# A change to a kernel

A Trainium2 kernel in raw Bass. Each change is traced through the code before it is run; then its result is given, and at the end why.

## The inputs

From the reference program:

~~~python
D_MODEL = 1024
BATCH = 1
SEQ = 512
DEPTH = 1
POOL_WINDOWS = (2, 4, 8, 16)
POOL_GROUPS = len(POOL_WINDOWS)
POOL_WIDTH = D_MODEL // 2
POOL_GW = POOL_WIDTH // POOL_GROUPS
N_HEADS = 16
HEAD_DIM = 64
N_KV_GROUPS = 2
HPG = N_HEADS // N_KV_GROUPS
NSA_WIDTH = N_HEADS * HEAD_DIM
KV_WIDTH = N_KV_GROUPS * HEAD_DIM
CMP_LEN = 32
CMP_STRIDE = 16
CMP_HIDDEN = 256
SEL_BLOCK = 64
N_SEL = 16
WINDOW = 512
Q_BLOCK = 64
SEL_BONUS = 1e4
NEG_INF = -1e30
ROPE_THETA = 10000.0
D_FF = 4 * D_MODEL
RMS_EPS = 1e-6
IN_SIZES = (POOL_WIDTH, NSA_WIDTH, KV_WIDTH, KV_WIDTH, KV_WIDTH, KV_WIDTH, KV_WIDTH, KV_WIDTH, 3 * N_HEADS, 2 * D_MODEL)
N_IN = sum(IN_SIZES)
IN_SPLITS = tuple(int(v) for v in np.cumsum(IN_SIZES)[:-1])
N_FOX_HEADS = 8
N_SB_HEADS = 8
FOX_WIDTH = N_FOX_HEADS * HEAD_DIM
SB_WIDTH = N_SB_HEADS * HEAD_DIM
N_GROUPS = 4
EXPERTS_PER_GROUP = 4
N_EXPERTS = N_GROUPS * EXPERTS_PER_GROUP
TOP_K_EXPERTS = 2
D_FF_EXPERT = D_MODEL // 2
Q_BLOCK_2 = 128
N_MOD = 6
def setup_inputs(seed=0):
    out = dict(first_inputs(seed))
    for name, value in second_inputs(seed + 1).items():
        if name != "x":
            out[name + "_2"] = value
    return out
def setup_inputs(seed=0):
    import zlib
    import numpy as np
    out = dict(_drawn_inputs(seed))
    spreads = {}
    factors = {'pe_k': 8.0,
     'pe_v': 2.815,
     'ada_b_2': 3.143,
     'norm1_g_2': 8.0,
     'b_forget_2': 8.0,
     'norm2_g_2': 4.841,
     'router_group_b_2': 64.0,
     'router_expert_b_2': 8.0,
     'final_g_2': 7.649}
    for name, (base, spread) in spreads.items():
        noise = np.random.default_rng([zlib.crc32(name.encode()), seed]).standard_normal(out[name].shape)
        drawn = base * np.exp(spread * noise) if base else spread * noise
        out[name] = jnp.asarray(drawn.astype(out[name].dtype))
    for name, factor in factors.items():
        out[name] = (out[name] * factor).astype(out[name].dtype)
    return out
~~~

## The kernel

This version passes the check below. Parts that the changes do not touch are left out, as marked.

~~~python
from contextlib import ExitStack
import numpy as np
import concourse.bass as bass
from concourse import mybir
F32 = mybir.dt.float32
F32R = mybir.dt.float32r
BF16 = mybir.dt.bfloat16
I32 = mybir.dt.int32
U32 = mybir.dt.uint32
ALU = mybir.AluOpType
ACT = mybir.ActivationFunctionType
AX = mybir.AxisListType.X
S = 512
# ... lines 14 to 16 left out
NRAW = 5
# ... lines 18 to 27 left out
VG_MIX, VG_MLP, VG_FIN, V_PS, VG1, VG2, V_C, V_BF = 0, 8, 16, 24, 28, 36, 44, 52
# ... lines 29 to 31 left out
    def up(self, *keys):
        self.n += self.step
        for k in keys:
            self.at[k] = self.n
        return self.sem, self.step
# ... lines 37 to 53 left out
class Psum:
# ... lines 55 to 58 left out
        self.ring, self.last = {}, [None] * 8
    def take(self, key, banks):
        self.ring[banks] = self.ring.get(banks, 0) + 1
        i = banks[self.ring[banks] % len(banks)]
        self.bank[key], self.prev[key] = i, self.last[i]
        self.last[i] = key
        return self.aps[i]
    def __getitem__(self, key):
        return self.aps[self.bank[key]]
def flat(a):
    return a.rearrange("p a b -> p (a b)")
def hif(ap):
    return ap.bitcast(F32)
def make_plan(t):
    plan = []
    def whole(name, kind="split"):
        plan.extend((name, u, kind) for u in range(t[name].shape[0]))
# ... lines 76 to 90 left out
    ada = 0
# ... lines 92 to 117 left out
def build_program(nc, t, ctx):
# ... lines 119 to 127 left out
    RAW = sb("RAW", [128, NRAW, 1024])
    X = sb("X", [128, 8, S])
    M = sb("M", [128, 8, S])
    PB = sb("PB", [128, 2, 1280])
    TB = sb("TB", [128, 3, 1280])
    PC = sb("PC", [128, 4, S])
    TAB = sb("TAB", [128, 2, S])
    VV = sb("VV", [128, 2, S])
    TMP = sb("TMP", [128, 4, S])
    identf = sb("identf", [128, 128])
    rotT = sb("rotT", [128, 128])
    onesf = sb("onesf", [128, 128])
# ... lines 140 to 147 left out
    vecs = sb("vecs", [128, 64])
    modt = sb("modt", [128, 48])
    gsc = sb("gsc", [128, 32])
    small = sb("small", [128, 64])
# ... lines 152 to 162 left out
    ps = Psum([ctx.enter_context(nc.psum_tensor(f"ps{i}", [128, 512], F32))[:, :] for i in range(8)])
    P = mark("pe_done")
    HI = mark("act_weights_hi")
    A = mark("act_done")
    LOV = mark("dve_weights_lo")
    V = mark("dve_done")
    LOP = mark("pool_weights_lo")
    G = mark("pool_done")
# ... lines 171 to 177 stand in the diff
    YS = [mark(f"unit_rows_stored{i}", 16) for i in range(2)]
    XE = [mark(f"extra_rows_landed{i}", 16) for i in range(2)]
    YE = [mark(f"extra_rows_stored{i}", 16) for i in range(2)]
    GAT = [mark(f"token_rows_landed{i}", 16) for i in range(4)]
    OUT = mark("out_stored", 16)
    EXTRA = mark("extra_units_over")
    plan, moe0, always = make_plan(t)
    IDX = {(name, u): n for n, (name, u, _) in enumerate(plan)}
    raws = [RAW[:, i, :] for i in range(NRAW)] + [RAW2[:, i, :] for i in range(8)]
    raws += [flat(M[:, 2 * j:2 * j + 2, :]) for j in range(4)] + [flat(PC[:, 2:4, :]), TB[:, 2, 0:1024]]
    NWIDE = NRAW + 14
    wide = [NWIDE - 1, NWIDE - 2] + list(range(NRAW, NRAW + 8)) + [(moe0 + i) % NRAW for i in range(NRAW)]
    wide += list(range(NRAW + 8, NWIDE - 2))
    LANDED = [mark(f"raw_landed{i}", 16) for i in range(NWIDE)]
    slot, raw_prev, held = {}, {}, {}
    spl, spl_prev, sheld, lo_by = {}, {}, {}, {}
    for n, (name, u, kind) in enumerate(plan):
        r = slot[n] = n % NRAW if n < moe0 else wide[(n - moe0) % NWIDE]
        raw_prev[n], held[r] = held.get(r), n
        if kind == "split":
# ... lines 198 to 202 left out
    LOADS, SPLITS = [[] for _ in plan], [[] for _ in plan]
    nl, nsp = 2, 2
    for n in range(len(plan)):
        end = always if n < always else len(plan)
# ... lines 207 to 210 left out
        while nsp <= min(n + NSPL - 1, end - 1):
            if plan[nsp][2] == "split":
# ... lines 213 to 218 left out
    def hi_half(act, n):
        act.wait_ge(*LANDED[slot[n]](n))
        if spl_prev[n] is not None:
            act.wait_ge(*P(("fed", spl_prev[n])))
        act.activation(RS[:, spl[n], 0, :], raws[slot[n]], ACT.Copy).then_inc(*HI.up(n))
    def lo_half(eng, n, mark):
        s = spl[n]
        eng.wait_ge(*HI(n))
        eng.tensor_tensor(RS[:, s, 1, :], raws[slot[n]], hif(RS[:, s, 0, :]), ALU.subtract).then_inc(*mark.up(n))
    def splits_act(act, n):
        for i in SPLITS[n]:
            hi_half(act, i)
    def splits_dve(dve, n):
        for i in SPLITS[n]:
            if lo_by[i] == "dve":
                lo_half(dve, i, LOV)
# ... lines 235 to 239 left out
    NR = small[:, 32:56]
    SQ2 = PB[:, 0, 0:512]
    Kz = M[:, :, :].rearrange("p (b g r) n -> p b g r n", b=2, g=2)
# ... lines 243 to 251 left out
    SCW = [PB[:, 1, 0:512], PB[:, 1, 512:1024]]
    gts = GTS.rearrange("p (i h b) -> p i h b", i=4, b=3)
    mcb = MCB.rearrange("p (i n) -> p i n", i=4)
# ... lines 255 to 261 stand in the diff
    VA = [VV[:, 0, :], VV[:, 1, :], TAB[:, 0, :], TAB[:, 1, :]]
    FB = [TMP[:, 0, :], TMP[:, 1, :]]
    ABT = TMP[:, :, :].rearrange("p a n -> p (a n)")[:, 0:1280]
    RW, RK, IO = flat(VBK[:, :, :])[:, 0:160], flat(KCZ[:, :, :])[:, 0:64], flat(VBK[:, :, :])[:, 160:288]
    G2, GF, G2B = flat(TAB[:, :, :]), flat(VV[:, :, :]), flat(TMP[:, 2:4, :])
# ... lines 267 to 273 left out
    GU = [PC[:, 0, :], PC[:, 1, :]]
    OB = [[flat(PC[:, 0:2, :]), flat(PC[:, 2:4, :])], [flat(TMP[:, 0:2, :]), flat(TMP[:, 2:4, :])],
          [PB[:, 0, 0:1024], PB[:, 1, 0:1024]], [TB[:, 0, 0:1024], TB[:, 1, 0:1024]]]
    GM_VECS = lambda base, k: vecs[:, base + k:base + k + 1]
    FIN = {i: [QKV[i - 1]] if i > 5 else [QKV[3], QKV[4]] if i == 5 else [QKV[i - 2]] for i in range(2, 15)}
    RB = (0, 1, 2, 3, 4, 5, 6)
# ... lines 280 to 288 left out
    def extra_units(eng, own, body):
# ... lines 290 to 292 left out
        before = [m.n for m in own]
# ... lines 294 to 297 left out
        with eng.Else():
            eng.nop()
            for m, n in zip(own, before):
                if m.n > n:
                    eng.sem_inc(m.sem, m.n - n)
    def tensor(pe):
        ps.restart()
        def take(key, banks=ALL8):
            b = ps.take(key, banks)
            if ps.prev[key] is not None:
                pe.wait_ge(*freed(ps.prev[key]))
            return b
        def dense(name, u, R, k0, K, ready=None, banks=ALL8):
# ... lines 311 to 313 left out
            for m in range(8 // K):
# ... lines 315 to 327 left out
                if m == 8 // K - 1:
                    last.then_inc(*P.up(key, ("fed", n)))
                else:
                    last.then_inc(*P.up(key))
        def dense_rows(name, R, banks, ready=None):
            for u in range(4):
# ... lines 334 to 336 left out
                for kk in range(2):
                    k = 2 * u + kk
                    wh, wl = (RS[:, s, x, kk * 512:kk * 512 + 512] for x in (0, 1))
                    for i in range(4):
# ... lines 341 to 347 left out
                        if k == 7 and i == 3:
                            last.then_inc(*P.up((name, i), ("fed", n)))
                        elif k == 7:
                            last.then_inc(*P.up((name, i)))
                        elif kk == 1 and i == 3:
                            last.then_inc(*P.up(("fed", n)))
# ... lines 354 to 357 left out
        def row_sums(key, acc, banks=ALL8):
# ... lines 359 to 362 left out
        def spread(key, j, banks=ALL8):
            b = take(key, banks)
            pe.wait_ge(*V(("dg", key)))
            pe.matmul(b[:, :], onesf[:, :], TMP[:, j, :], start=True, stop=True).then_inc(*P.up(key))
# ... lines 367 to 390 left out
        def compress_in():
            for kv in range(2):
                b = take(("ch", kv), B67)
                pe.wait_ge(*V(("cmp", kv)))
                for c in range(4):
                    n = IDX["w_c", kv * 4 + c]
                    pe.wait_ge(*LANDED[slot[n]](n))
# ... lines 398 to 401 left out
                    last.then_inc(*P.up(("fed", n), ("ch", kv)))
# ... lines 403 to 443 left out
        for i, u in enumerate(QKV):
            dense("w_qkv", u, RH, 0, 8, (lambda k: V(("h", k))) if i == 0 else None, RB6)
            if i == 1:
                pe.wait_ge(*LD["onesf"](0))
# ... lines 448 to 450 left out
                pe.wait_ge(*LD["identf"](0))
# ... lines 452 to 464 left out
        def attend(tag, N, head, needs, values, start, odd_bank):
# ... lines 466 to 481 left out
            for n in range(N + 3):
# ... lines 483 to 497 left out
                if 1 <= n <= N:
                    m = n - 1
                    for j in (0, 1, 3, 2):
# ... lines 501 to 503 left out
                        for ii in range(j, 4):
                            if j == 0:
                                pe.wait_ge(*V((tag + "pt", m, ii)))
                            last = pe.transpose(ps.aps[bi][:, o + 128 * (ii - j):o + 128 * (ii - j) + 128],
                                                PB[:, m % 2, OFF[ii] + 128 * j:OFF[ii] + 128 * j + 128],
                                                identf[:, :])
                        if j != 1:
                            last.then_inc(*P.up((tag + "tp", m, bi)))
        def nsa_start(m):
            if m % 4 == 0:
                pr = m // 4
                b = take(("o", pr), (7,))
                pe.wait_ge(*V("vbk"))
                pe.wait_ge(*A(("ev", ("cb", pr // 2))))
                pe.matmul(b[:, :], VBK[:, 2 * (pr // 4) + pr % 2, :], PC[:, pr // 2, :], start=True, stop=False,
                          skip_group_check=True)
# ... lines 520 to 532 left out
        def second_u(u):
            b = take(("yp", u))
            pe.wait_ge(*V(("uc", u)))
            pe.matmul(b[:, :], WP[:, 128 * u:128 * u + 128], UC, start=True, stop=True).then_inc(*P.up(("yp", u)))
        for m in range(8):
            if m >= 4:
                dense("w_u", m - 4, RH, 0, 8)
                if m == 4:
                    pe.wait_ge(*LD["wp"](0))
# ... lines 542 to 547 left out
        second_u(3)
        for m in range(8):
            dense("w_ga", m, RH, 0, 8)
            if m % 2 == 1:
# ... lines 552 to 573 stand in the diff
                if f == m == 0:
# ... lines 575 to 589 stand in the diff
        row_sums(("rms", 4), SQ2)
        spread(("rmsb", 4), 3)
        spread(("rmsb", 3), 2)
        for u in range(4):
# ... lines 594 to 598 left out
        def fox_start(m):
            if m % 2 == 0:
                take(("fo", m // 2), (7,))
# ... lines 602 to 604 left out
        attend("f", 8, lambda n: (QA[:, n // 2, :], M[:, n, :]),
# ... lines 606 to 612 left out
        def sb_scores(n):
            bs = [take(("z", n, x), (sets[n % 2][x],)) for x in range(3)]
            if n == 0:
                pe.wait_ge(*A(("ev", ("w2_kb", 3))))
            for j in (0, 1, 3, 2):
                x, o = SBP[j]
                w = 512 - 128 * j
                last = pe.matmul(bs[x][:, o:o + w], KB[:, n // 2, 128 * j:128 * j + 128], M[:, n, 128 * j:512],
                                 start=(o == 0), stop=False, skip_group_check=True)
            last.then_inc(*P.up(("z", n)))
        def sb_suffix(m):
            SPt = PB[:, m % 2, :]
            pe.wait_ge(*G(("mk", m)))
            for j in (0, 1, 3, 2):
# ... lines 627 to 629 left out
                pe.matmul(b[:, o:o + w], ntri[:, :], SPt[:, PACK[j]:PACK[j] + w], start=False, stop=False,
                          skip_group_check=True)
# ... lines 632 to 634 left out
                last = pe.matmul(b[:, o:o + 128], identb[:, :], maskt[:, :], start=False, stop=True,
                                 skip_group_check=True)
                if j != 1:
                    last.then_inc(*P.up(("su", m, x)))
        def sb_values(n):
            b = take(("so", n // 2), (6, 7))
            for j in range(4):
                for m in (n - 3, n - 2):
# ... lines 643 to 647 left out
                    last = pe.matmul(b[r0:r0 + 64, 128 * j:512], VA[j][:, 64 * m:64 * m + 64],
                                     TB[:, m % 3, PACK[j]:PACK[j] + 512 - 128 * j], start=(j == 0), stop=False,
                                     skip_group_check=True)
# ... lines 651 to 675 left out
        pe.wait_ge(*LD["rw"](0))
# ... lines 677 to 694 left out
        for ii in range(4):
            last = pe.matmul(b[:, 64:80], onesb[:, :], MB[:, 16 * ii:16 * ii + 16], start=False, stop=(ii == 3),
                             skip_group_check=True)
# ... lines 698 to 715 left out
        def up(u, name, bi):
            d = XH[u % 2]
            b = take((name, u), (bi,))
            for c in range(4):
                n = IDX[name, (u, c)]
                s = spl[n]
                pe.wait_ge(*HI(n))
                for kk in range(2):
                    k = 2 * c + kk
                    if k in (0, 4) and name == "w_gate":
                        pe.wait_ge(*V(("xh", u, k // 4)))
                    xh, xlo = (d[:, x, k // 4, 128 * (k % 4):128 * (k % 4) + 128] for x in (0, 1))
                    wh, wl = (RS[:, s, x, 512 * kk:512 * kk + 512] for x in (0, 1))
                    pe.matmul(b[:, :], xh, wh, start=(k == 0), stop=False)
                    pe.matmul(b[:, :], xlo, wh, start=False, stop=False)
                    if kk == 0:
                        pe.wait_ge(*lo(n))
                    last = pe.matmul(b[:, :], xh, wl, start=False, stop=(k == 7))
                last.then_inc(*P.up(("fed", n), (name, u)))
        def down(u):
# ... lines 736 to 738 left out
            for c in range(4):
# ... lines 740 to 752 left out
                last.then_inc(*P.up(("fed", n), ("dn", u, 1)))
# ... lines 754 to 774 left out
    def scalar(act):
# ... lines 776 to 780 left out
        def root(key, col, src=None):
            act.wait_ge(*P(key))
            act.activation(NR[:, col:col + 4], ps[key][:, 0:4], ACT.Sqrt, bias=small[:, 0:1], scale=1.0 / D).then_inc(
                *A.up(("ev", key)))
        act.dma_start(vecs[:, :], t["vecs"]).then_inc(*LD["vecs"].up(0))
        act.wait_ge(*LD["vecs"](0))
# ... lines 787 to 799 left out
        def cmp_front(Q):
            W = SCW[Q % 2]
            if Q == 0:
                act.wait_ge(*P(("fed", IDX["w_c", 7])))
# ... lines 804 to 882 left out
        act.dma_start(WP, t["w_pool"]).then_inc(*LD["wp"].up(0))
        act.dma_start(ICT, t["ict"]).then_inc(*LD["ict"].up(0))
# ... lines 885 to 887 left out
        def scaled_y(u):
            evict(("yp", u), PC[:, u, :], scale=GM_VECS(V_PS, u))
        for m in range(8):
            if m >= 4:
                splits_act(act, IDX["w_u", m - 4])
                if m > 4:
                    scaled_y(m - 5)
            splits_act(act, IDX["w_gb", m])
            sigmoid("w_gb", m)
            if m % 2 == 1:
                splits_act(act, IDX["w_nsa", m - 1])
                splits_act(act, IDX["w_nsa", m])
        scaled_y(3)
        act.wait_ge(*P(("fed", IDX["w_nsa", 7])))
        for u in range(4):
            act.wait_ge(*A(("ev", ("yp", u))))
            act.activation(RA[:, 0, u, :], PC[:, u, :], ACT.Copy).then_inc(*A.up(("yh", u)))
        def merged_hi(k, tag):
            act.wait_ge(*G((tag + "sum", k)))
            act.activation(RH[:, 0, k, :], M[:, k, :], ACT.Copy).then_inc(*A.up((tag, k)))
        for m in range(8):
            splits_act(act, IDX["w_ga", m])
            sigmoid("w_ga", m)
            if m == 7:
                act.wait_ge(*P(("fed", IDX["w_ga", 7])))
                for k in range(6):
                    merged_hi(k, "mg")
            if m % 2 == 1:
                splits_act(act, IDX["w_pp", m // 2])
        for k in (6, 7):
            merged_hi(k, "mg")
        for m in range(8):
            splits_act(act, IDX["w_out", m])
            act.wait_ge(*V(("ev", ("w_out", m))))
            if m == 0:
                square("sq2a", 0, RST)
                act.wait_ge(*P(("fed", IDX["w_pp", 3])))
            else:
                if m >= 3:
                    act.wait_ge(*(V(("sq2", m - 2)) if m - 2 == 7 else G(("sq2", m - 2))))
                elif m == 1:
# ... lines 929 to 945 stand in the diff
                if f == m == 0:
                    root(("rms", 2), 0)
                    evict(("rmsb", 2), RST)
                i = m % 2
                act.wait_ge(*P(("w_ff1", 8 * f + m)))
                if f == 0 and m < 2:
                    act.wait_ge(*V(("sq2", 7)))
                else:
                    act.wait_ge(*V(("ev", ("w_ff1", 8 * f + m - 2))))
                act.activation(TMP[:, i, :], ps["w_ff1", 8 * f + m], ACT.Relu).then_inc(*A.up(("relu", 8 * f + m)))
                act.wait_ge(*V(("ff", 8 * f + m)))
# ... lines 957 to 969 stand in the diff
                    act.wait_ge(*V(("ev", ("w_ff2", 24 + m))))
                    if m == 0:
                        act.wait_ge(*V(("ff", 31)))
# ... lines 973 to 986 stand in the diff
        for k in range(8):
            act.wait_ge(*V(("h2w", k)))
            act.activation(RH[:, 0, k, :], TMP[:, k % 4, :], ACT.Identity, bias=modt[:, k:k + 1]).then_inc(
                *A.up(("h2", k)))
        def fin_z(name, u, scale, free):
            act.wait_ge(*P((name, u)))
            if free is not None:
                act.wait_ge(*free)
# ... lines 995 to 1000 stand in the diff
        splits_act(act, IDX["w2_fa", 0])
        act.wait_ge(*V(("h2", 7)))
        evict(("w2_fa", 0), TMP[0:8, 0, :], ACT.Identity, slice(0, 8), bias=vecs[0:8, V_BF:V_BF + 1], also=["fy"])
# ... lines 1004 to 1008 left out
        act.activation(TMP[0:8, 1, :], TMP[0:8, 1, :], ACT.Ln, bias=small[0:8, 1:2]).then_inc(*A.up("fln"))
        act.wait_ge(*V("fscan"))
        act.dma_start(t["nf"], TMP[0:8, 3, :]).then_inc(*LD["nf"].up(0))
        for u in range(4):
            splits_act(act, IDX["w2_ka", u])
            fin_z("w2_ka", u, 1.0, V("kz2") if u == 0 else None)
        for u in range(4):
            splits_act(act, IDX["w2_va", u])
# ... lines 1017 to 1022 left out
        for u in range(4):
            splits_act(act, IDX["w2_qb", u])
            fin_z("w2_qb", u, 0.125, P(("fpv", 7)) if u == 0 else None)
        for u in range(4):
            splits_act(act, IDX["w2_kb", u])
            evict(("w2_kb", u), KB[:, u, :])
        def sb_logs(n):
# ... lines 1030 to 1039 left out
            act.activation(ABT, ABT, ACT.Ln, bias=small[:, 1:2]).then_inc(*A.up(("absln", n)))
# ... lines 1041 to 1061 left out
        def gate(name, m):
# ... lines 1063 to 1065 left out
            elif m >= 4:
                act.wait_ge(*G(("mg2sum", m - 4)))
            elif m == 0:
# ... lines 1069 to 1071 left out
        for m in range(0, 8, 2):
            for name in ("w2_ga", "w2_gb"):
                for mm in (m, m + 1):
                    splits_act(act, IDX[name, mm])
                    gate(name, mm)
                if name == "w2_ga":
                    splits_act(act, IDX["w2_fox", m // 2])
                else:
                    if m == 6:
                        act.wait_ge(*P(("fed", IDX["w2_gb", 7])))
                        for k in range(6):
                            merged_hi(k, "mg2")
                    splits_act(act, IDX["w2_sb", m // 2])
        act.dma_start(RW, t["rw"]).then_inc(*LD["rw"].up(0))
        act.dma_start(RK, t["rk"]).then_inc(*LD["rk"].up(0))
        act.dma_start(IO, t["io"]).then_inc(*LD["io"].up(0))
        for k in (6, 7):
            merged_hi(k, "mg2")
        one_row = lambda a: a.rearrange("(o n) -> o n", o=1).broadcast_to([128, 1024])
        for m in range(8):
            splits_act(act, IDX["w2_out", m])
# ... lines 1093 to 1095 left out
            else:
                if m >= 3:
                    act.wait_ge(*G(("sq5", m - 2)))
                elif m == 1:
                    act.wait_ge(*G(("mg2sum", 7)))
# ... lines 1101 to 1107 stand in the diff
        for k in range(8):
            act.wait_ge(*V(("htw", k)))
            act.activation(M[:, k, :], M[:, k, :], ACT.Identity, bias=modt[:, 24 + k:25 + k]).then_inc(*A.up(("ht", k)))
        evict("logits", TMP[0:20, 0, :], ACT.Identity, slice(0, 20), bias=vecs[0:20, V_BF + 1:V_BF + 2])
# ... lines 1112 to 1117 left out
        def load_x(u):
# ... lines 1119 to 1121 left out
            elif u < 16 or u >= 18:
# ... lines 1123 to 1133 left out
        def tiles(name, u):
            for c in range(4):
                splits_act(act, IDX[name, (u, c)])
# ... lines 1137 to 1165 left out
        act.activation(small[:, 24:25], small[:, 1:2], ACT.Sqrt).then_inc(*A.up("root0"))
        def normed(i):
            act.wait_ge(*V(("q3", i)))
            act.activation(OB[i][0], OB[i][0], ACT.Copy, scale=small[:, 16 + i:17 + i]).then_inc(*A.up(("q4", i)))
        for i in range(4):
            act.wait_ge(*V(("y2", i)))
            act.activation(OB[i][1], OB[i][0], ACT.Square, accum_out=small[:, 16 + i:17 + i]).then_inc(*A.up(("q1", i)))
# ... lines 1173 to 1177 left out
    def vector(dve):
        def tt(out, a, b, op, *keys):
            dve.tensor_tensor(out, a, b, op).then_inc(*V.up(*keys))
        def after(*keys):
            for k in keys:
                dve.wait_ge(*V(k))
# ... lines 1184 to 1190 left out
        dve.memset(small[:, 0:1], EPS).then_inc(*V.up("eps"))
        dve.memset(small[:, 1:2], 1.0).then_inc(*V.up("const"))
# ... lines 1193 to 1226 left out
        def blocks(u):
# ... lines 1228 to 1241 left out
            for lp in range(16):
                o = FP[kv][:, lp * 62:lp * 62 + 62].rearrange("p (g n) -> p g n", g=2)
                dve.tensor_scalar(o, F2[:, :, 2 * lp:2 * lp + 481:16], PE2[:, kv * 16 + lp:kv * 16 + lp + 1], None,
                                  ALU.add).then_inc(*V.up(("cmp", kv)))
# ... lines 1246 to 1265 left out
        def compress_out():
            for kv in range(2):
# ... lines 1268 to 1275 left out
                if kv == 0:
                    dve.wait_ge(*P(("ck", 0)))
                    dve.tensor_copy(T0, ps["ck", 0][:, 0:62]).then_inc(*V.up(("ev", ("ck", 0))))
                    dve.wait_ge(*LD["ctb"](0))
# ... lines 1280 to 1327 left out
        for i, u in enumerate(QKV):
# ... lines 1329 to 1335 left out
            elif i == 1:
                row_root(("rms", 1))
                dve.wait_ge(*LD["identf"](0))
                after(("rr", ("rms", 1)))
                diagonal(("rmsb", 1), 0, 3)
                for h in range(2):
                    dve.memset(M[:, 4 * h:4 * h + 4, :], 0.0).then_inc(*V.up("kzero"))
# ... lines 1343 to 1415 left out
        def pooled(u):
# ... lines 1417 to 1429 left out
            if u == 0:
                dve.wait_ge(*LD["ict"](0))
# ... lines 1432 to 1435 left out
        for m in range(8):
# ... lines 1437 to 1439 left out
            splits_dve(dve, IDX["w_gb", m])
            scaled_gate("w_gb", m)
            if m % 2 == 1:
                for mm in (m - 1, m):
                    splits_dve(dve, IDX["w_nsa", mm])
                    merge_first(("w_nsa", mm), "w_gb", mm, "mg")
        for u in range(4):
            dve.wait_ge(*A(("yh", u)))
            tt(RA[:, 1, u, :], PC[:, u, :], hif(RA[:, 0, u, :]), ALU.subtract, ("ya", u))
        def merged_lo(k, tag):
            if k % 2 == 0:
                dve.wait_ge(*A((tag, k)))
                tt(RH[:, 1, k, :], M[:, k, :], hif(RH[:, 0, k, :]), ALU.subtract, (tag, k))
        for m in range(8):
            splits_dve(dve, IDX["w_ga", m])
# ... lines 1455 to 1458 left out
            if m % 2 == 1:
                splits_dve(dve, IDX["w_pp", m // 2])
# ... lines 1461 to 1464 left out
        def residual(name, u, m):
            dve.wait_ge(*P((name, u)))
            tt(X[:, m, :], X[:, m, :], ps[name, u], ALU.add, ("ev", (name, u)))
        def last_square(tag, prev):
            dve.wait_ge(*A((tag + "a", 7)))
            dve.wait_ge(*prev)
            tt(RST, RST, TMP[:, 1, :], ALU.add, (tag, 7))
        for m in range(8):
            splits_dve(dve, IDX["w_out", m])
# ... lines 1474 to 1477 left out
                last_square("sq2", G(("sq2", 6)))
            dve.wait_ge(*A(("ha", m)))
            dve.scalar_tensor_tensor(RA[:, 1, m, :], X[:, m, :], GM_VECS(VG_MLP, m), hif(RA[:, 0, m, :]), ALU.mult,
# ... lines 1481 to 1496 stand in the diff
                i = m % 2
                splits_dve(dve, IDX["w_ff1", x])
                if x == 0:
# ... lines 1500 to 1507 left out
                tt(TMP[:, 2 + i, :], TMP[:, i, :], ps["w_ff1", x], ALU.mult, ("ev", ("w_ff1", x)))
                after(("ev", ("w_ff1", x)))
                tt(TMP[:, 2 + i, :], TMP[:, 2 + i, :], RST, ALU.mult, ("ff", x))
                if i == 0:
# ... lines 1512 to 1528 stand in the diff
                if f == 3 and m == 7:
                    last_square("sq3", G(("sq3", 6)))
                if f == 3 and m:
                    dve.wait_ge(*A(("sq4a", m)))
                    if m > 1:
# ... lines 1534 to 1540 stand in the diff
        after(("rr", ("rms", 3)))
        tt(NR[:, 4:8], NR[:, 0:4], NR[:, 0:4], ALU.mult, "n2a")
        after("n2a")
        dve.wait_ge(*P(("rms", 4)))
# ... lines 1545 to 1552 left out
        for k in range(8):
            j = k % 4
            if k == 0:
                dve.wait_ge(*P(("rmsb", 4)))
                after("ggs")
            elif k == 2:
                dve.wait_ge(*P(("rmsb", 3)))
            elif k >= 4:
                dve.wait_ge(*A(("h2", k - 4)))
            dve.scalar_tensor_tensor(TMP[:, j, :], X[:, k, :], gsc[:, 16 + k:17 + k], ps["rmsb", 4], ALU.mult,
                                     ALU.mult).then_inc(*V.up(("h2w", k), ("ev", ("rmsb", 4))))
            dve.wait_ge(*A(("h2", k)))
            dve.scalar_tensor_tensor(RH[:, 1, k, :], TMP[:, j, :], modt[:, k:k + 1], hif(RH[:, 0, k, :]), ALU.add,
                                     ALU.subtract).then_inc(*V.up(("h2", k)))
        for k in range(8):
            dve.scalar_tensor_tensor(X[:, k, :], X[:, k, :], GM_VECS(VG_FIN, k), ps["rmsb", 3], ALU.mult,
                                     ALU.mult).then_inc(*V.up(("x2", k), ("ev", ("rmsb", 3))))
        for u in range(4):
            splits_dve(dve, IDX["w2_qa", u])
        splits_dve(dve, IDX["w2_fa", 0])
# ... lines 1573 to 1576 left out
        tt(TMP[0:8, 2, :], TMP[0:8, 0, :], TMP[0:8, 1, :], ALU.add, "fsp")
# ... lines 1578 to 1580 left out
        dve.tensor_tensor_scan(TMP[0:8, 3, :], TMP[0:8, 2, :], TMP[0:8, 0, :], 0.0, ALU.add, ALU.add).then_inc(
# ... lines 1582 to 1591 left out
                dve.tensor_copy(VA[i], ps[name, i]).then_inc(*V.up(("ev", (name, i))))
# ... lines 1593 to 1601 left out
        def sb_softplus(n):
# ... lines 1603 to 1605 left out
            for x, o, w in SEGS:
                dve.scalar_tensor_tensor(PB[:, n % 2, o:o + w], ps["z", n, x][:, 0:w], 0.0, ABT[:, o:o + w], ALU.max,
                                         ALU.add).then_inc(*V.up(("sps", n)))
# ... lines 1609 to 1631 left out
        for m in range(8):
            splits_dve(dve, IDX["w2_out", m])
            dve.wait_ge(*P(("w2_out", m)))
            dve.scalar_tensor_tensor(X[:, m, :], ps["w2_out", m], modt[:, 16 + m:17 + m], X[:, m, :], ALU.mult,
                                     ALU.add).then_inc(*V.up(("ev", ("w2_out", m))))
            if m == 7:
                last_square("sq5", G(("sq5", 6)))
        dve.wait_ge(*LD["g2r"](0))
        dve.wait_ge(*LD["g2b"](0))
# ... lines 1641 to 1695 left out
        dve.wait_ge(*LD["rk"](0))
# ... lines 1697 to 1719 left out
        dve.tensor_tensor_scan(xi, xe, xa, 0.0, ALU.add, ALU.add).then_inc(*chain())
# ... lines 1721 to 1733 left out
        dve.wait_ge(*LD["io"](0))
# ... lines 1735 to 1809 left out
        dve.wait_ge(*LD["gfb"](0))
        for i in range(4):
            A_, B_ = OB[i]
            dve.wait_ge(*GAT[i](1))
            for hf in range(2):
                h = slice(512 * hf, 512 * hf + 512)
                dve.wait_ge(*P(("xr", i, hf)))
                dve.scalar_tensor_tensor(A_[:, h], A_[:, h], WK[:, 0, i:i + 1], ps["xr", i, hf], ALU.mult,
                                         ALU.add).then_inc(*V.up(("y1", i)))
            after(("y1", i))
            dve.scalar_tensor_tensor(A_, B_, WK[:, 1, i:i + 1], A_, ALU.mult, ALU.add).then_inc(*V.up(("y2", i)))
# ... lines 1821 to 1823 left out
    def gpsimd(pool):
        def tt(out, a, b, op, *keys):
            pool.tensor_tensor(out, a, b, op).then_inc(*G.up(*keys))
# ... lines 1827 to 1959 left out
        pool.wait_ge(*LD["gfb"](0))
# ... lines 1961 to 1963 left out
    def sync(sp):
        def late(n):
            name, (u, c), _ = plan[n]
            j = u - 16
            if j not in unit_of:
                unit_of[j] = sp.value_load(EXI[0:1, j:j + 1], min_val=0, max_val=15)
            return t[name][bass.ds(unit_of[j], 1), c, :, :].rearrange("a p n -> (a p) n")
        def load(n):
            name, u, _ = plan[n]
            r, before = slot[n], raw_prev[n]
            if before is None and r >= NRAW:
                if r < NRAW + 8:
                    sp.wait_ge(*P(("w2_sb", 7)))
                elif r < NRAW + 12:
                    sp.wait_ge(*P(("hr", 3, 1)))
# ... lines 1979 to 1984 stand in the diff
                sp.wait_ge(*lo(before))
            if n >= always:
                src = late(n)
            elif n >= moe0:
# ... lines 1989 to 1991 left out
            sp.dma_start(raws[r], src).then_inc(*LANDED[r].up(n))
# ... lines 1993 to 1996 left out
        def const(name, dst):
            sp.dma_start(dst, t[name]).then_inc(*LD[name].up(0))
        unit_of = {}
        for i in range(4):
            sp.dma_start(X[:, 2 * i:2 * i + 2, :], t["xT"][:, 2 * i:2 * i + 2, :]).then_inc(*XL[i].up(0))
            if i < 2:
                load(i)
        for name, dst in (("onesf", onesf), ("identf", identf), ("rotT", rotT)):
            const(name, dst[:, :])
        const("tab", TAB[:, :, :])
        for name, dst in (("ntri", ntri[:, :]), ("nones", nones[:, :]), ("sltm", sltm[:, :]),
                          ("maskb", PC[:, 2, 0:128]), ("maskt", PC[:, 2, 128:256]), ("pe2", PE2[:, :]), ("mcb", MCB),
                          ("cw2", CW2), ("ctb", CTB)):
            const(name, dst)
        first_ff, first_sb = IDX["w_ff1", 0], IDX["w2_qb", 0]
        for n in range(first_ff):
            loads(plan[n][:2])
        zeroed = 0
        for n in range(first_ff, first_sb):
            loads(plan[n][:2])
            if plan[n][0] == "w_ff1" and zeroed < 2 * NUNIT - 16:
                if zeroed == 0:
                    sp.wait_ge(*V("zeros"))
                u = zeroed
                dst = t["xs"][128 * u:128 * u + 128, :] if u < NUNIT else t["ys"][128 * (u - 7):128 * (u - 7) + 128, :]
                sp.dma_start(dst, ZEROS).then_inc(*ZERO.up("all"))
                zeroed += 1
        def forget_row(n):
            if n >= 2:
                sp.wait_ge(*V(("fmx", n - 2, 0)))
            sp.dma_start(FB[n % 2], t["nf"][n:n + 1, :].broadcast_to([128, 512])).then_inc(*LD[f"fb{n % 2}"].up(n))
        sp.wait_ge(*LD["nf"](0))
# ... lines 2029 to 2034 left out
        def extra():
            for n in range(always, len(plan)):
                loads(plan[n][:2])
            for i in range(2):
                sp.wait_ge(*XE[i](max(u for u in range(16, NUNIT) if u % 2 == i)))
                sp.wait_ge(*YE[i](max(u for u in range(16, NUNIT) if u % 2 == i)))
            for m in LANDED:
                sp.wait_ge(m.sem, m.n)
        extra_units(sp, [], extra)
        sp.nop().then_inc(*EXTRA.up(0))
        for i in range(4):
            if i < 2:
                sp.wait_ge(*G(("q5", i)))
                sp.dma_start(t["out"][0, 128 * i:128 * i + 128, :], OB[i][1]).then_inc(*OUT.up("all"))
                continue
            for hf in range(2):
                h = slice(512 * hf, 512 * hf + 512)
                sp.wait_ge(*V(("o", i, hf)))
                sp.dma_start(t["out"][0, 128 * i:128 * i + 128, h], OB[i][1][:, h]).then_inc(*OUT.up("all"))
        sp.wait_ge(*OUT("all"))
# ... lines 2055 to 2079 left out
def constants():
# ... lines 2081 to 2106 left out
    c["ctb"] = np.concatenate([np.tile(co, (2, 2)), np.tile(si, (2, 2))], axis=1)
# ... lines 2108 to 2110 left out
    c["ict"] = np.tile(np.concatenate([1.0 / np.minimum(np.arange(16) + 1, w) for w in (2, 4, 8, 16)]).astype(f), (128, 1))
    rk = np.zeros((128, 64), f)
    rk[:, 0:16] = np.tile(np.array([4, 3, 2, 1], f), 4)
# ... lines 2114 to 2116 left out
    c["io"] = np.tile(np.arange(128, dtype=f), (128, 1))
    return c
def layout(i):
# ... lines 2120 to 2137 left out
    a["w_ff1"] = tiles(i["w_ff1"][0])
# ... lines 2139 to 2141 left out
    a["ada"] = np.ascontiguousarray(aw).reshape(48, 128, 1024)
    a["adab"] = cols(i["ada_b_2"][0], 48)
    a["g2b"] = np.asarray(i["ada_b_2"])[0, 5120:6144]
# ... lines 2145 to 2157 left out
    a["vecs"] = vec
    rw = np.concatenate([np.asarray(i["router_group_w_2"])[0], np.asarray(i["router_expert_w_2"])[0]], axis=1)
    a["rw"] = rw.reshape(8, 128, 20).transpose(1, 0, 2).reshape(128, 160)
# ... lines 2161 to 2167 left out
def build(nc, arrays):
    t = {}
    for name, a in arrays.items():
        t[name] = nc.dram_tensor(f"in_{name}", a.shape, mybir.dt.from_np(a.dtype), kind="ExternalInput").ap()
# ... lines 2172 to 2178 stand in the diff
    import concourse.bacc as bacc
    from concourse.bass_utils import run_bass_kernel_spmd
    nc = bacc.Bacc("TRN2", target_bir_lowering=False, num_devices=1)
    arrays = layout(inputs)
# ... lines 2183 to 2185 left out
~~~

## The check

Each version is built for the chip and then run in the instruction-level simulator with its race detector on. The run must end, and the outputs must be finite and agree with the reference within bounds. A version can fail by a data race, a semaphore race, a deadlock, NaN or inf, wrong values, a read of memory that it has not written, or a refusal by the build. The simulator fills memory that was never written with NaN and refuses most reads of bytes that still belong to an earlier tile.

## Change 1, to the kernel above

~~~diff
--- before.py
+++ after.py
@@ -171,7 +171,7 @@
     XL = [mark(f"x_landed{i}", 16) for i in range(4)]
     LD = {n: mark(f"landed_{n}", 16) for n in (
         "vecs", "onesf", "identf", "rotT", "tab", "ntri", "nones", "sltm", "maskb", "maskt", "pe2", "mcb", "cw2",
-        "ctb", "wp", "ict", "mod", "modt", "adab", "nf", "fb0", "fb1", "rw", "rk", "io", "g2r", "g2b", "gfb")}
+        "ctb", "wp", "ict", "mod", "adab", "nf", "fb0", "fb1", "rw", "rk", "io", "g2r", "g2b", "gfb")}
     ZERO = mark("slots_zeroed", 16)
     SCAT = mark("rows_scattered", 16)
     XS = [mark(f"unit_rows_landed{i}", 16) for i in range(2)]
@@ -255,7 +255,8 @@
     UU, UA, UB, UC = PB[:, 0, 0:512], PB[:, 0, 512:1024], PB[:, 1, 0:512], PB[:, 1, 512:1024]
     WP, ICT = TB[:, 0, 0:512], TB[:, 1, 0:64]
     CA = small[:, 8:16]
-    MROW = PC[:, 0:3, :]
+    ACC = [flat(M[:, 2 * j:2 * j + 2, :]) for j in range(4)] + [flat(PC[:, 2 * j:2 * j + 2, :]) for j in range(2)]
+    G2ROW = PC[:, 0, :]
     ZEROS = TB[:, 2, 0:1024]
     ADB = RT[:, 512:560]
     QA = KB = PC
@@ -552,22 +553,18 @@
                 dense("w_pp", m // 2, RA, 0, 4, (lambda k: V(("ya", k))) if m == 1 else None)
         for m in range(8):
             dense("w_out", m, RH, 0, 8, (lambda k: V(("mg", k)) if k % 2 == 0 else G(("mg", k))) if m == 0 else None)
-        def ada_unit(u):
-            if u >= 48:
-                return
-            n = IDX["ada", u]
-            J, k, half = u // 16, (u % 16) // 2, u % 2
-            if u == 0:
-                pe.wait_ge(*V("ca"))
-            if u % 16 == 0:
-                take(("ada", J), (7,))
-            pe.wait_ge(*LANDED[slot[n]](n))
+        def modulation():
+            b = take("modt", (7,))
+            pe.wait_ge(*V(("ada", 47)))
+            for j in range(40):
+                last = pe.matmul(b[:, j:j + 1], ACC[j // 8][:, 128 * (j % 8):128 * (j % 8) + 128], onesf[:, 0:1],
+                                 start=True, stop=True)
+            last.then_inc(*P.up("modt"))
+            b = take("g2row", (7,))
             for c in range(2):
-                cc = 2 * half + c
-                last = pe.matmul(ps["ada", J][32 * cc:32 * cc + 1, :], CA[:, k:k + 1],
-                                 raws[slot[n]][:, 512 * c:512 * c + 512], start=(k == 0), stop=(k == 7),
-                                 skip_group_check=True)
-            last.then_inc(*P.up(("fed", n), ("ada", J)))
+                last = pe.matmul(b[32 * c:32 * c + 1, :], onesf[:, 0:1], ACC[5][:, 512 * c:512 * c + 512], start=True,
+                                 stop=True, skip_group_check=True)
+            last.then_inc(*P.up("g2row"))
         for f in range(4):
             for m in range(8):
                 dense("w_ff1", 8 * f + m, RA, 0, 8, (lambda k: V(("ha", k))) if f == m == 0 else None, RB)
@@ -575,15 +572,11 @@
                     pe.wait_ge(*V(("sq2", 7)))
                     row_sums(("rms", 2), RST, RB)
                     spread(("rmsb", 2), 3, RB)
-                ada_unit(16 * f + m)
-            if f == 3:
-                b = take("modt", RB)
-                pe.wait_ge(*LD["modt"](0))
-                pe.transpose(b[:, 0:48], TMP[0:48, 0, 0:128], identf[0:48, 0:48]).then_inc(*P.up("modt"))
+                if f == 3 and m == 1:
+                    modulation()
             for m in range(8):
                 dense("w_ff2", 8 * f + m, RH, 0, 8,
                       (lambda k: V(("ft", 8 * f + k)) if k % 2 == 0 else G(("ft", 8 * f + k))) if m == 0 else None, RB)
-                ada_unit(16 * f + 8 + m)
         pe.wait_ge(*V(("sq3", 7)))
         row_sums(("rms", 3), RST)
         pe.wait_ge(*V(("sq4", 7)))
@@ -929,17 +922,8 @@
                     act.wait_ge(*G(("mgsum", 7)))
                 square("sq2a", m, TMP[:, m % 2, :])
             act.activation(RA[:, 0, m, :], X[:, m, :], ACT.Copy, scale=GM_VECS(VG_MLP, m)).then_inc(*A.up(("ha", m)))
+        act.dma_start(ADB, t["adab"]).then_inc(*LD["adab"].up(0))
         act.activation(CA, vecs[:, V_C:V_C + 8], ACT.Sigmoid).then_inc(*A.up("ca"))
-        def mod_rows(J):
-            for cc in range(4):
-                act.wait_ge(*V(("mrow", J, cc)))
-                act.dma_start(t["mod"][4 * J + cc:4 * J + cc + 1, :], MROW[32 * cc:32 * cc + 1, J, :]).then_inc(
-                    *LD["mod"].up((J, cc)))
-        def ada_unit(u):
-            if u < 48:
-                splits_act(act, IDX["ada", u])
-                if u % 16 == 15:
-                    mod_rows(u // 16)
         for f in range(4):
             for m in range(8):
                 splits_act(act, IDX["w_ff1", 8 * f + m])
@@ -957,13 +941,12 @@
                 if m == 0:
                     act.wait_ge(*P(("fed", IDX["w_ff2", 8 * f - 1] if f else IDX["w_out", 7])))
                 act.activation(RH[:, 0, m, :], TMP[:, 2 + i, :], ACT.Copy).then_inc(*A.up(("fh", 8 * f + m)))
-                ada_unit(16 * f + m)
+                if 16 * f + m < 48:
+                    splits_act(act, IDX["ada", 16 * f + m])
             if f == 3:
-                act.wait_ge(*LD["mod"]((2, 3)))
-                act.wait_ge(*V(("ev", ("w_ff1", 30))))
-                act.dma_start(TMP[0:48, 0, 0:128], t["mod"].rearrange("a b -> (a b)").rearrange("(m p) -> m p", p=128)
-                              ).then_inc(*LD["modt"].up(0))
-                act.dma_start(ADB, t["adab"]).then_inc(*LD["adab"].up(0))
+                for c in range(2):
+                    act.wait_ge(*V(("g2row", c)))
+                    act.dma_start(t["mod"][c:c + 1, :], G2ROW[32 * c:32 * c + 1, :]).then_inc(*LD["mod"].up(c))
             for m in range(8):
                 splits_act(act, IDX["w_ff2", 8 * f + m])
                 if f == 3:
@@ -973,14 +956,13 @@
                         square("sq3a", 0, RST)
                         square("sq4a", 0, SQ2, scale=GM_VECS(VG_FIN, 0))
                     else:
-                        if m == 2:
-                            act.wait_ge(*P("modt"))
-                        elif m >= 3:
+                        if m >= 3:
                             act.wait_ge(*V(("sq4", m - 2)))
                         square("sq3a", m, TMP[:, m % 2, :])
                         act.wait_ge(*(V(("sq3", 7)) if m == 7 else G(("sq3", m))))
                         square("sq4a", m, TMP[:, m % 2, :], scale=GM_VECS(VG_FIN, m))
-                ada_unit(16 * f + 8 + m)
+                if 16 * f + 8 + m < 48:
+                    splits_act(act, IDX["ada", 16 * f + 8 + m])
         root(("rms", 3), 0)
         act.wait_ge(*V("n2m"))
         act.activation(NR[:, 4:8], NR[:, 4:8], ACT.Sqrt, bias=small[:, 0:1], scale=1.0 / D).then_inc(*A.up("n2r"))
@@ -995,6 +977,7 @@
             act.activation(M[0:64, 2 * u, :], ps[name, u][0:64, :], ACT.Copy, scale=scale).then_inc(*A.up((name, u)))
             act.activation(M[64:128, 2 * u + 1, :], ps[name, u][64:128, :], ACT.Copy, scale=scale).then_inc(
                 *A.up(("ev", (name, u))))
+        act.wait_ge(*LD["mod"](1))
         for u in range(4):
             splits_act(act, IDX["w2_qa", u])
             evict(("w2_qa", u), QA[:, u, :], scale=0.125)
@@ -1101,7 +1084,7 @@
                 square("sq5a", m, TMP[:, m % 2, :])
             if m == 2:
                 act.wait_ge(*P(("so", 4)))
-                act.dma_start(G2, one_row(t["mod"][10:12, :].rearrange("a b -> (a b)"))).then_inc(*LD["g2r"].up(0))
+                act.dma_start(G2, one_row(t["mod"].rearrange("a b -> (a b)"))).then_inc(*LD["g2r"].up(0))
                 act.dma_start(G2B, one_row(t["g2b"])).then_inc(*LD["g2b"].up(0))
                 act.dma_start(GF, one_row(t["final_g"])).then_inc(*LD["gfb"].up(0))
         root(("rms", 5), 0)
@@ -1481,16 +1464,22 @@
                                      ALU.subtract).then_inc(*V.up(("ha", m)))
         dve.wait_ge(*A("ca"))
         tt(CA, CA, vecs[:, V_C:V_C + 8], ALU.mult, "ca")
+        after("ca")
         dve.memset(ZEROS, 0.0).then_inc(*V.up("zeros"))
         def ada_unit(u):
-            if u < 48:
-                splits_dve(dve, IDX["ada", u])
-                if u % 16 == 15:
-                    J = u // 16
-                    dve.wait_ge(*P(("fed", IDX["ada", u])))
-                    for cc in range(4):
-                        dve.tensor_copy(MROW[32 * cc:32 * cc + 1, J, :], ps["ada", J][32 * cc:32 * cc + 1, :]).then_inc(
-                            *V.up(("mrow", J, cc), ("ev", ("ada", J))))
+            if u >= 48:
+                return
+            n = IDX["ada", u]
+            splits_dve(dve, n)
+            J, k, half = u // 16, (u % 16) // 2, u % 2
+            acc = ACC[2 * J + half]
+            dve.wait_ge(*LANDED[slot[n]](n))
+            if k == 0:
+                dve.tensor_scalar(acc, raws[slot[n]], CA[:, 0:1], None, ALU.mult).then_inc(*V.up(("ada", u)))
+                return
+            after(("ada", u - 2))
+            dve.scalar_tensor_tensor(acc, raws[slot[n]], CA[:, k:k + 1], acc, ALU.mult, ALU.add).then_inc(
+                *V.up(("ada", u)))
         for f in range(4):
             for m in range(8):
                 x = 8 * f + m
@@ -1512,17 +1501,21 @@
                     dve.wait_ge(*A(("fh", x)))
                     tt(RH[:, 1, m, :], TMP[:, 2, :], hif(RH[:, 0, m, :]), ALU.subtract, ("ft", x))
                 ada_unit(16 * f + m)
-            if f == 3:
-                dve.wait_ge(*LD["adab"](0))
-                dve.wait_ge(*P("modt"))
-                tt(modt[:, :], ps["modt"][:, 0:48], ADB, ALU.add, ("ev", "modt"))
-                after(("ev", "modt"))
-                dve.scalar_tensor_tensor(gsc[:, 0:8], modt[:, 8:16], small[:, 1:2], vecs[:, VG1:VG1 + 8], ALU.add,
-                                         ALU.mult).then_inc(*V.up("g1s"))
-                dve.scalar_tensor_tensor(gsc[:, 8:16], modt[:, 32:40], small[:, 1:2], vecs[:, VG2:VG2 + 8], ALU.add,
-                                         ALU.mult).then_inc(*V.up("g2s"))
-                after("g1s")
-                tt(gsc[:, 16:24], gsc[:, 0:8], vecs[:, VG_FIN:VG_FIN + 8], ALU.mult, "ggs")
+                if x == 25:
+                    dve.wait_ge(*LD["adab"](0))
+                    dve.wait_ge(*P("modt"))
+                    tt(modt[:, 0:40], ps["modt"][:, 0:40], ADB[:, 0:40], ALU.add, ("ev", "modt"))
+                    after(("ev", "modt"))
+                    dve.scalar_tensor_tensor(gsc[:, 0:8], modt[:, 8:16], small[:, 1:2], vecs[:, VG1:VG1 + 8], ALU.add,
+                                             ALU.mult).then_inc(*V.up("g1s"))
+                    dve.scalar_tensor_tensor(gsc[:, 8:16], modt[:, 32:40], small[:, 1:2], vecs[:, VG2:VG2 + 8], ALU.add,
+                                             ALU.mult).then_inc(*V.up("g2s"))
+                    after("g1s")
+                    tt(gsc[:, 16:24], gsc[:, 0:8], vecs[:, VG_FIN:VG_FIN + 8], ALU.mult, "ggs")
+                    dve.wait_ge(*P("g2row"))
+                    for c in range(2):
+                        dve.tensor_copy(G2ROW[32 * c:32 * c + 1, :], ps["g2row"][32 * c:32 * c + 1, :]).then_inc(
+                            *V.up(("g2row", c), ("ev", "g2row")))
             for m in range(8):
                 splits_dve(dve, IDX["w_ff2", 8 * f + m])
                 residual("w_ff2", 8 * f + m, m)
@@ -1534,7 +1527,7 @@
                         after(("sq4", m - 1))
                     tt(SQ2, SQ2, TMP[:, m % 2, :], ALU.add, ("sq4", m))
                 ada_unit(16 * f + 8 + m)
-                if f == 0 and m == 1:
+                if f == 3 and m == 1:
                     for h in range(2):
                         dve.memset(M[:, 4 * h:4 * h + 4, :], 0.0).then_inc(*V.up("kz2"))
         row_root(("rms", 3))
@@ -1979,6 +1972,8 @@
                 else:
                     sp.wait_ge(*A(("sh", 4)))
                     sp.wait_ge(*V(("ev", ("so", 4))))
+            elif before is not None and plan[before][0] == "ada":
+                sp.wait_ge(*V(("ada", plan[before][1])))
             elif before is not None and plan[before][2] == "raw":
                 sp.wait_ge(*P(("fed", before)))
             elif before is not None:
@@ -2172,7 +2167,7 @@
     t["out"] = nc.dram_tensor("out_0", (1, S, D), F32, kind="ExternalOutput").ap()
     t["xs"] = nc.dram_tensor("xs", (NUNIT * 128, D), F32, kind="Internal").ap()
     t["ys"] = nc.dram_tensor("ys", (NUNIT * 128, D), F32, kind="Internal").ap()
-    t["mod"] = nc.dram_tensor("mod", (12, 512), F32, kind="Internal").ap()
+    t["mod"] = nc.dram_tensor("mod", (2, 512), F32, kind="Internal").ap()
     t["nf"] = nc.dram_tensor("nf", (8, 512), F32, kind="Internal").ap()
     program(nc, t)
 def kernel(**inputs):
~~~

### Trace

Step 1. Hunks in order.
- Marks: `modt` leaves `LD`, so one semaphore fewer.
- Buffers: `MROW` becomes `ACC`, four `[128,1024]` views of `M` and two of `PC`; `G2ROW = PC[:, 0, :]`.
- Tensor: `ada_unit` goes; `modulation` takes bank 7 twice (`modt`, `g2row`) after `w_ff1` unit 25. The transpose through `TMP` goes.
- Scalar: the `adab` DMA moves ahead of the f loops; two row DMAs to `t["mod"]` replace twelve; `P("modt")` at m == 2 goes; a wait `LD["mod"](1)` precedes `w2_qa`; the `G2` source becomes all of `mod`.
- Vector: the products run here, with `modt`, `gsc` and `G2ROW` at x == 25; the `kz2` memset moves to f == 3.
- Sync: a raw slot last held by `ada` is released by `V(("ada", u))`.
- `mod` shrinks to (2,512).

Step 2. Arithmetic of the sum. Unit u gives J = u//16, k = (u%16)//2, half = u%2. u=0 writes `ACC[0]` by `tensor_scalar`; u=1 writes `ACC[1]`; u=2 has k=1 and adds into `ACC[0]` after `("ada", 0)`. u=16 starts `ACC[2]`; u=46 and 47 finish `ACC[4]` and `ACC[5]` with k=7. The old code put J, `cc = 2*half+c` in `mod` row 4J+cc, so half h of J covers columns 2048J+1024h onward. That is block 2J+h, matching `ACC`. Column j of `modt` sums over partitions `ACC[j//8]` at 128*(j%8): flat index 128j+p, the same as the old transpose. j runs 0..39, blocks 0..4; block 5 is the old `mod[10:12]`, now in two rows. Values agree.

Step 3. Are columns 40..47 of `modt` read? Printed reads are `k`, `8:16`, `16+m`, `24+k`, `32:40`. None reaches 40, and the gate used `G2` already. Left-out lines cannot be checked.

Step 4. Operand legality. `scalar_tensor_tensor` reads SBUF raw and SBUF acc, both from partition 0, with `[128,1]` scalar `CA[:, k:k+1]`. `CA` is written by the vector engine and `after("ca")` now waits before the first scalar read; the Trainium skill's VectorE page warns that a same-engine read-after-write is not safe. Chained accumulations wait on u-2. The matmul takes 128 partitions of `ACC`, M=128, one column; the row form puts M=1 at partitions 0 and 32, positions the old code used as well. `onesf` was waited for in the `w_qkv` loop.

Step 5. Do repeated `start=True` matmuls in one bank destroy columns? Each is a complete group with `stop=True`. The Trainium skill's PSUM page says `first_mm` clears bits and not data, so column 0 survives column 39's start. The rows at 0 and 32 lie in different quadrants. No accumulation is left open.

Step 6. First write to `M` at u=0. Readers are the merged splits: scalar hi, vector lo for even k, pool lo for odd k. The tensor queue waits `V(("mg", k))` or `G(("mg", k))` at `w_out` 0, and vector then waits `P(("w_out", m))`. The even lo waits `A((tag, k))`; the odd side's pool lines are left out, though its `mg` mark comes out of the same split. The old memset of `M` sat one trip later with the same orders behind it.

Step 7. `PC` as `ACC[4:6]`. Its last printed uses are `yh` by scalar and `ya` by vector; `w_pp` waited for `ya` and vector itself waited for `A(("yh", u))`. The first new write is u=32 in f=2. `G2ROW` overwrites part of `ACC[4]` only after vector waits `P("modt")`, whose increment is on the last of 40 matmuls; matmuls complete in order. `ACC[5]` is `PC[:, 2:4, :]`, disjoint from it.

Step 8. `kz2` at f == 3, m == 1 of `w_ff2`. Tensor reads of `M` end at `P("modt")`, waited for at x == 25. Consumers wait `V("kz2")` in `fin_z("w2_ka", 0)`, later in scalar order. Nothing printed needs it sooner.

Step 9. Raw slots. SP loads n over an ada item after `V(("ada", u))`, an increment on the instruction that reads the raw. That reader waited `LANDED[slot[n]](n)`, so no later landing can satisfy the wait early. Does any wait on `P(("fed", ada))` survive? The printed raw branch comes after the new `elif`, and `spl_prev` presumably concerns split kinds only. None is seen.

Step 10. Could look-ahead now hang? `splits_dve(dve, n)` precedes the ada read and may wait `HI(i)` with i up to n+NSPL-1. That load needs slot occupant i-5 consumed. It is circular only if i-5 >= n, that is NSPL >= 6. `NSPL` is left out. Each split slot costs 8 KiB (`RS[:, s, 2, 1024]`), which makes six or more unlikely beside `X`, `M`, `RAW` and the rest. With NSPL at most 5 the occupant is at most n-1, which vector has already passed; scalar's split at the next `w_ff1` needs at most the ada before it, reached after `fh` already issued.

Step 11. The handshake at unit 25. Tensor finishes `w_ff1` 25, waits `V(("ada", 47))` (f=2, m=7 of `w_ff2`), writes `modt`, then waits for bank 7's release, `("ev", "modt")`. Vector at x=25 needs `P(("w_ff1", 25))`, relu 25, `adab` and `P("modt")`; none needs unit 26. Vector then waits `P("g2row")`, issued right after. Scalar sits at relu 26, harmless. `RB` is banks 0..6, so bank 7 has no other taker between; the next `ALL8` taker finds `("ev", "g2row")`.

Step 12. Removed waits. `P("modt")` at m == 2 protected `TMP[0:48, 0]` from the square; that transpose no longer exists. `TMP[:, 0]` was last read by vector's `("ev", ("w_ff1", 30))`, earlier than `ff` 31, on which scalar waited. m == 3 still waits `sq4` 1.

Step 13. `mod` in DRAM. Row c is stored after `V(("g2row", c))`; both stores share one semaphore but the only wait is for the total, 32, so partial counts cannot satisfy it. `evict` into `QA` = `PC` comes after it, as does the `G2` load. Other `PC` rows are covered: `g2row` follows `P("g2row")`.

Step 14. `ADB = RT[:, 512:560]` now lands before the f loops. Is `RT` used there by anything through x == 25? Its declaration and users are left out. Printed f-loop lines touch `RST`, `TMP`, `RA`, `RH`, `PB`, `X` and others, none by this name. Earlier users belong to attention, ahead of `w_out`. This stays the one access no printed line closes.

Step 15. Weighing. No printed fault was found. The riskiest new access is the vector write into `M` and `PC` shared with tensor reads; `dve.wait_ge(*P("modt"))` and `P("g2row")` close the reuse, and the `w_out` chain closes the start. Remaining doubt lies in the early `adab` landing and in `NSPL`. The forecast is a pass.

Verdict before the run: it passes the check (chance of passing: 80 in 100).

### Result

The version passed the check. It also gave the right result on a Trainium2 chip.

## Why change 1 passed

A near version deadlocked:

~~~text
DeadlockException: Deadlock detected!
simulate(): machine quiescent with 27 timeline(s) still parked — deadlock:
  core 0 I-12277: parked on SemWait { wait: SyncWait { sync_type: semaphore, id: 100, ant_name: Some("pe_done"), wait_mode: sem_ge_imm, wait_value: Some(398), wait_reg: None }, receive_overhead_ns: 4 }
  core 0 I-15638: parked on SemWait { wait: SyncWait { sync_type: semaphore, id: 100, ant_name: Some("pe_done"), wait_mode: sem_ge_imm, wait_value: Some(397), wait_reg: None }, receive_overhead_ns: 7 }
[cut]
~~~

From that version to this one:

~~~diff
--- before.py
+++ after.py
@@ -1503,19 +1503,18 @@
                 ada_unit(16 * f + m)
                 if x == 25:
+                    dve.wait_ge(*LD["adab"](0))
+                    dve.wait_ge(*P("modt"))
+                    tt(modt[:, 0:40], ps["modt"][:, 0:40], ADB[:, 0:40], ALU.add, ("ev", "modt"))
+                    after(("ev", "modt"))
+                    dve.scalar_tensor_tensor(gsc[:, 0:8], modt[:, 8:16], small[:, 1:2], vecs[:, VG1:VG1 + 8], ALU.add,
+                                             ALU.mult).then_inc(*V.up("g1s"))
+                    dve.scalar_tensor_tensor(gsc[:, 8:16], modt[:, 32:40], small[:, 1:2], vecs[:, VG2:VG2 + 8], ALU.add,
+                                             ALU.mult).then_inc(*V.up("g2s"))
+                    after("g1s")
+                    tt(gsc[:, 16:24], gsc[:, 0:8], vecs[:, VG_FIN:VG_FIN + 8], ALU.mult, "ggs")
                     dve.wait_ge(*P("g2row"))
                     for c in range(2):
                         dve.tensor_copy(G2ROW[32 * c:32 * c + 1, :], ps["g2row"][32 * c:32 * c + 1, :]).then_inc(
                             *V.up(("g2row", c), ("ev", "g2row")))
-            if f == 3:
-                dve.wait_ge(*LD["adab"](0))
-                dve.wait_ge(*P("modt"))
-                tt(modt[:, 0:40], ps["modt"][:, 0:40], ADB[:, 0:40], ALU.add, ("ev", "modt"))
-                after(("ev", "modt"))
-                dve.scalar_tensor_tensor(gsc[:, 0:8], modt[:, 8:16], small[:, 1:2], vecs[:, VG1:VG1 + 8], ALU.add,
-                                         ALU.mult).then_inc(*V.up("g1s"))
-                dve.scalar_tensor_tensor(gsc[:, 8:16], modt[:, 32:40], small[:, 1:2], vecs[:, VG2:VG2 + 8], ALU.add,
-                                         ALU.mult).then_inc(*V.up("g2s"))
-                after("g1s")
-                tt(gsc[:, 16:24], gsc[:, 0:8], vecs[:, VG_FIN:VG_FIN + 8], ALU.mult, "ggs")
             for m in range(8):
                 splits_dve(dve, IDX["w_ff2", 8 * f + m])
~~~

The most fragile place is bank 7, which `modulation()` takes twice. `b = take("g2row", (7,))` makes the tensor queue wait for the release of the previous key, `("ev", "modt")`. Only the vector line `tt(modt[:, 0:40], ..., ("ev", "modt"))` signals that. In this version it stands at `x == 25`, after `dve.wait_ge(*P("modt"))` and before `dve.wait_ge(*P("g2row"))`. Each wait's producer therefore lies behind something already done: the 40 column matmuls, then the copy to `modt`, then the two row matmuls.

In the near version the copy stood under `if f == 3:`, after the whole `w_ff1` loop, while the wait for `g2row` stayed at `x == 25`. Vector waited for row matmuls that tensor could not issue until vector reached the later copy. This cycle comes from the code.

The message fits but does not name engines. The marks after `w_ff1` unit 25 are `modt`, `g2row`, then `w_ff1` unit 26, one `pe_done` step each. Likely 397 is `g2row`, awaited by vector (I-15638), and 398 is unit 26, awaited by scalar's relu (I-12277).

Bank 7 is outside `RB`, so the `w_ff1` and `w_ff2` units do not take it in between.

The trace in hindsight. The forecast was right. Step 11 decided it: it names tensor's wait for `("ev", "modt")` and has vector reach `P("g2row")` after the copy. Step 15 then ranks the `M` and `PC` writes as riskiest; the near run points to the order in step 11. Step 6 is false in "The old memset of `M` sat one trip later": the first new write is at `w_ff1` trip 0, the old memset at `w_ff2` trip 1 of f = 0, nine inner trips later. Its conclusion survives. Steps 6, 10 and 14 rested on left-out lines: the pool split, the value of `NSPL`, and the users of `RT`. The pass settles that none of them failed in this run.

To carry over. When one PSUM bank is taken twice in a row by the producer, check that the consumer evacuates the first result before it waits for the second, since the second take waits for that evacuation.
